# A change to a kernel

A Trainium2 kernel in raw Bass for eight cores. Each change is traced through the code before it is run; then its result is given, and at the end why.

## The inputs

From the reference program:

~~~python
D_MODEL = 1024
BATCH = 8
SEQ = 2048
DEPTH = 1
GDN_HEADS = 8
GDN_HEAD_DIM = 128
GDN_WIDTH = GDN_HEADS * GDN_HEAD_DIM
GDN_CONV = 4
CHUNK = 64
CONV_WIDTH = 1024
SHORT_CONV = 3
MIX_WIDTH = GDN_WIDTH + CONV_WIDTH
EPS = 1e-6
PROJ_SPLITS = (
    3 * GDN_WIDTH,
    GDN_WIDTH,
    GDN_HEADS,
    GDN_HEADS,
    CONV_WIDTH,
    CONV_WIDTH,
    CONV_WIDTH,
    CONV_WIDTH,
)
PROJ_WIDTH = sum(PROJ_SPLITS)
def setup_inputs(seed: int = 0) -> dict:
    key = jax.random.key(seed)
    ks = jax.random.split(key, 12)
    f32 = jnp.float32
    x = jax.random.normal(ks[0], (BATCH, SEQ, D_MODEL), f32)
    norm_in_w = 1.0 + 0.02 * jax.random.normal(ks[1], (DEPTH, D_MODEL), f32)
    w_in = jax.random.normal(ks[2], (DEPTH, D_MODEL, PROJ_WIDTH), f32) * D_MODEL ** -0.5
    conv_qkv_w = jax.random.normal(ks[3], (DEPTH, GDN_CONV, 3 * GDN_WIDTH), f32) * GDN_CONV ** -0.5
    A_log = jnp.log(jax.random.uniform(ks[4], (DEPTH, GDN_HEADS), f32, minval=1.0, maxval=16.0))
    dt = jnp.exp(jax.random.uniform(ks[5], (DEPTH, GDN_HEADS), f32,
                                    minval=math.log(1e-3), maxval=math.log(1e-1)))
    dt_bias = dt + jnp.log(-jnp.expm1(-dt))
    gdn_norm_w = 1.0 + 0.02 * jax.random.normal(ks[6], (DEPTH, GDN_HEAD_DIM), f32)
    conv_w = jax.random.normal(ks[7], (DEPTH, SHORT_CONV, CONV_WIDTH), f32) * SHORT_CONV ** -0.5
    conv_b = 0.01 * jax.random.normal(ks[8], (DEPTH, CONV_WIDTH), f32)
    w_out = jax.random.normal(ks[9], (DEPTH, MIX_WIDTH, D_MODEL), f32) * MIX_WIDTH ** -0.5
    final_norm_w = 1.0 + 0.02 * jax.random.normal(ks[10], (D_MODEL,), f32)
    return {"x": x, "norm_in_w": norm_in_w, "w_in": w_in, "conv_qkv_w": conv_qkv_w,
            "A_log": A_log, "dt_bias": dt_bias, "gdn_norm_w": gdn_norm_w,
            "conv_w": conv_w, "conv_b": conv_b, "w_out": w_out,
            "final_norm_w": final_norm_w}
~~~

## The kernel

This version passes the check below. Parts that the changes do not touch are left out, as marked.

~~~python
import numpy as np
from contextlib import ExitStack
import concourse.bass as bass
import concourse.mybir as mybir
from concourse.bass_utils import run_bass_kernel_spmd
F32 = mybir.dt.float32
BF16 = mybir.dt.bfloat16
F32R = mybir.dt.float32r
AF = mybir.ActivationFunctionType
ALU = mybir.AluOpType
L = 2048
D = 1024
NT = 16
EPS = 1e-6
NEG = -30000.0
NH = 8
NU = NH * 4
NXT = 6
T = 20.0
PROJ = {"k": 0.0, "q": 3.2, "v": 10.8}
CONV = {"k": 6.4, "q": 8.6, "v": 17.6}
Z_AT = 14.0
TURN_K, GRAM, QQ_AT, TURN_V = 11.0, 12.0, 17.2, 26.5
WINDOW = 25.0
SOLVE, BACK, SPREAD = 21.5, 33.0, 41.0
INV = {"Q": 44.6, "QT": 45.2, "Q2": 47.6, "QU": 48.2, "Q2T": 50.2, "Q2W": 52.4, "Q4T": 53.0, "Q4W": 55.8}
SCAN, TILE = 56.0, 5.0
OUT_AT, TURN_O = 87.4, 90.0
T_CONV = NU * T + 100.0
T_OUT = T_CONV + 128 * 2.0 + 10.0
def play(*streams):
    live = []
    for s in streams:
        at = next(s, None)
        if at is not None:
            live.append([at, len(live), s])
    while live:
        first = min(live, key=lambda e: (e[0], e[1]))
        at = next(first[2], None)
        if at is None:
            live.remove(first)
        else:
            first[0] = at
def bank_table():
    uses = []
    for n in range(NU):
        o = T * n
        for s in "kqv":
            uses.append((o + PROJ[s], o + PROJ[s] + 4.1, ("P" + s, n)))
            uses.append((o + CONV[s], o + CONV[s] + 3.2, ("C" + s, n)))
        uses.append((o + Z_AT, o + Z_AT + 4.5, ("Z", n)))
        uses.append((o + TURN_K, o + TURN_K + 1.5, ("KT", n)))
        uses.append((o + GRAM, o + GRAM + 3.4, ("G0", n)))
# ... lines 54 to 75 left out
BANKS = bank_table()
def chain_use(k, j, i):
    u = 12 * k + 3 * j + i
    return 5 + u % 2, u // 2
class Count:
    def __init__(self, sem):
        self.sem = sem
        self.n = 0
    def up(self, instruction):
        self.n += 1
        instruction.then_inc(self.sem, 1)
        return self.n
    def wait(self, engine):
        engine.wait_ge(self.sem, self.n)
def build_nc():
    nc = bass.Bass("TRN2", target_bir_lowering=False)
    def din(name, shape):
        return nc.dram_tensor(name, list(shape), F32, kind="ExternalInput").ap()
# ... lines 94 to 111 left out
    y_d = nc.dram_tensor("y", [L, D], F32, kind="ExternalOutput").ap()
    scr_g = nc.dram_tensor("scr_g", [NU, 512], F32, kind="Internal").ap()
    scr_x = nc.dram_tensor("scr_x", [2, 128, 512], F32, kind="Internal").ap()
    scr_uv = nc.dram_tensor("scr_uv", [2, 32, 512], F32, kind="Internal").ap()
# ... lines 116 to 118 left out
    def sb(name, shape, dt=F32):
        return es.enter_context(nc.sbuf_tensor("s_" + name, list(shape), dt))
    def sbe(name, shape, dt=F32):
        return esE.enter_context(nc.sbuf_tensor("s_" + name, list(shape), dt))
    def sbg(name, shape, dt=F32):
        return esG.enter_context(nc.sbuf_tensor("s_" + name, list(shape), dt))
    def sem(name):
        return es.enter_context(nc.semaphore(name))
# ... lines 127 to 130 left out
    identb = sb("identb", [128, 128], BF16)
    ltri = sb("ltri", [128, 128])
    ones = sb("ones", [128, 128])
    mneg = sb("mneg", [128, 128])
    offm = sb("offm", [128, 128])
    diagm = sb("diagm", [128, 128])
    id16 = sb("id16", [32, 16, 16])
    gnw = sb("gnw", [128, 1])
    cqw = sb("cqw", [128, 96])
# ... lines 140 to 147 left out
    PB = [es.enter_context(nc.psum_tensor(f"p_pb{i}", [128, 512], F32)) for i in range(8)]
# ... lines 149 to 158 left out
    kq = sbg("kq", [128, 4, 2, 512], F32R)
    Vs = sbg("Vs", [128, 3, 4, 128], F32R)
    AQ = sbg("AQ", [128, 4, 4, 128], F32R)
    Xoff = sbg("Xoff", [128, 2, 4, 128], F32R)
    Q1, Q1T, Q2, Q2T, Q4T = (sbg(n, [128, 4, 128], F32R) for n in ("Q1", "Q1T", "Q2", "Q2T", "Q4T"))
    xp = {s: sbg("xp" + s, [128, 515], F32R) for s in "kqv"}
    dg = {s: sbg("dg" + s, [128, 4, 128], F32R) for s in "kqv"}
    vT = sbg("vT", [128, 512], F32R)
    zs = sbg("zs", [128, NT, 128], BF16)
    gc = sbg("gc", [128, 8, NT])
# ... lines 169 to 174 left out
    Grow = [sbg(f"Grow{i}", [128, 512]) for i in range(2)]
    td = sbg("td", [128, 512])
# ... lines 177 to 188 left out
    junk2 = sbg("junk2", [128, 4, 128])
    junk4 = sbg("junk4", [128, 4, 128])
    Xf = sbg("Xf", [128, 4, 128], F32R)
    Xb = sbg("Xb", [32, 16, 16])
    Uw = sbg("Uw", [32, 16, 16])
    tw = sbg("tw", [32, 16, 16])
    UVb = sbg("UVb", [32, 16, 2, 16])
    UVc = sbg("UVc", [128, 4, 2, 16])
    UV = sbg("UV", [128, 2, 4, 128], F32R)
    W = [sbg(f"W{i}", [128, 4, 128], F32R) for i in range(2)]
    Ks = [sbg(f"Ks{i}", [128, 4, 128], F32R) for i in range(4)]
    zt = [sbg(f"zt{i}", [128, 128], F32R) for i in range(2)]
    yv = [sbg(f"yv{i}", [128, 128], F32R) for i in range(2)]
    Sst = [sbg(f"S{i}", [128, 128], F32R) for i in range(2)]
    Ob = [sbg(f"Ob{i}", [128, 4, 128]) for i in range(2)]
    ob = [sbg(f"ob{i}", [128, 4, 128], BF16) for i in range(2)]
    esG.close()
    mixC = sb("mixC", [128, 8, L], BF16)
    Csb = [sb(f"Csb{i}", [128, 512]) for i in range(2)]
# ... lines 208 to 218 left out
    id_in, nw_in, c_sp, c_pool = sem("id_in"), sem("nw_in"), sem("c_sp"), sem("c_pool")
# ... lines 220 to 222 left out
    fn_in = sem("fn_in")
    xr_in = [sem(f"xr_in{i}") for i in range(3)]
    y_out = [sem(f"y_out{i}") for i in range(3)]
    g_out, x_out, xb_in, uv_out, uv_in = (sem(n) for n in ("g_out", "x_out", "xb_in", "uv_out", "uv_in"))
    gr_in = [sem(f"gr_in{i}") for i in range(2)]
    idb_ok, idr_ok, ones_ok, ea_ok = (sem(n) for n in ("idb_ok", "idr_ok", "ones_ok", "ea_ok"))
    sq1_ok, ms1_ok, rs1_ok, hb_ok, hp_full, hTa_ok, hTd_ok = (
        sem(n) for n in ("sq1_ok", "ms1_ok", "rs1_ok", "hb_ok", "hp_full", "hTa_ok", "hTd_ok"))
    bg_mm, bg_ok, beta_ok, dt_ok, sp_ok, g3_ok, gc_mm, gc_ok, gt_mm, gt_ok, ec_all, nec_ok, dl_ok, ed_all = (
        sem(n) for n in ("bg_mm", "bg_ok", "beta_ok", "dt_ok", "sp_ok", "g3_ok", "gc_mm", "gc_ok", "gt_mm", "gt_ok",
                         "ec_all", "nec_ok", "dl_ok", "ed_all"))
    full = [sem(f"b{i}_full") for i in range(8)]
    read = [sem(f"b{i}_read") for i in range(8)]
    tail_ok, dg_ok = sem("tail_ok"), sem("dg_ok")
    td_ok, dm_ok, ec_ok, qc_ok, nk_ok, pk_ok, sk_ok, xoff_ok, uvb_ok, uv_ok, s0_ok, osq_ok, mo_ok, ro_ok, ob_ok = (
        sem(n) for n in ("td_ok", "dm_ok", "ec_ok", "qc_ok", "nk_ok", "pk_ok", "sk_ok", "xoff_ok", "uvb_ok", "uv_ok", "s0_ok",
                         "osq_ok", "mo_ok", "ro_ok", "ob_ok"))
    xp30_ok, acc3_ok, mixc_ok, sq3_ok, ms3_ok, rs3_ok, y_ok = (
        sem(n) for n in ("xp30_ok", "acc3_ok", "mixc_ok", "sq3_ok", "ms3_ok", "rs3_ok", "y_ok"))
    own_act, own_dve, own_pool = sem("own_act"), sem("own_dve"), sem("own_pool")
    N_SP = 16 * 11
    N_POOL = 16
    def blk(tb):
        return slice(tb * 512, (tb + 1) * 512)
    def tok(t):
        return slice(t * 128, (t + 1) * 128)
    def bank(key):
        return PB[BANKS[key][0]]
    def wait_full(h, key):
        b, i = BANKS[key]
        h.wait_ge(full[b], i + 1)
    def wait_read(h, key):
        b, i = BANKS[key]
        h.wait_ge(read[b], i + 1)
    def wait_free(h, key):
        b, i = BANKS[key]
        if i:
            h.wait_ge(read[b], i)
    def filled(key, instruction):
        instruction.then_inc(full[BANKS[key][0]], 1)
    def taken(key, instruction):
        instruction.then_inc(read[BANKS[key][0]], 1)
    def wait_chain_full(h, k, j, i):
        b, c = chain_use(k, j, i)
        h.wait_ge(full[b], c + 1)
    def wait_chain_read(h, k, j, i):
        b, c = chain_use(k, j, i)
        h.wait_ge(read[b], c + 1)
    def wait_chain_free(h, k, j, i):
        b, c = chain_use(k, j, i)
        if c:
            h.wait_ge(read[b], c)
    def wait_state(h, k, j):
        if k % 4 == 0 and j == 0:
            h.wait_ge(s0_ok, k // 4 + 1)
        elif j:
            wait_chain_read(h, k, j - 1, 2)
        else:
            wait_chain_read(h, k - 1, 3, 2)
    with nc.Block() as block:
        @block.sync
        def _(sp):
# ... lines 285 to 300 left out
            def decay_rows(n):
                if n >= 2:
                    yield T * (n - 2) + WINDOW + 1.0
                    sp.wait_ge(ec_ok, n - 1)
                else:
                    yield T * (n - 3)
                sp.dma_start(out=Grow[n % 2][:], in_=scr_g[n:n + 1, :].partition_broadcast(128)).then_inc(gr_in[n % 2], 16)
            def blocks(n):
                s = n % 2
                yield T * n + 16.8
                wait_read(sp, ("G0", n))
                wait_read(sp, ("G1", n))
                sp.dma_start(out=scr_x[s], in_=Xf[:].rearrange("p t n -> p (t n)").bitcast(F32)).then_inc(x_out, 16)
                yield T * n + 18.8
                sp.wait_ge(x_out, 16 * (n + 1))
                for t in range(4):
                    diag = bass.AP(scr_x.tensor, s * 65536 + t * 128, [[16 * 512 + 16, 8], [512, 16], [1, 16]])
                    sp.dma_start(out=Xb[t * 8:(t + 1) * 8], in_=diag).then_inc(xb_in, 16)
                yield T * n + BACK + 0.1
                sp.wait_ge(uvb_ok, n + 1)
                sp.dma_start(out=scr_uv[s], in_=UVb[:].rearrange("p a u b -> p (a u b)")).then_inc(uv_out, 16)
                yield T * n + BACK + 2.2
                sp.wait_ge(uv_out, 16 * (n + 1))
                if n:
                    sp.wait_ge(uv_ok, 2 * n)
                rows = bass.AP(scr_uv.tensor, s * 16384, [[32, 128], [4096, 4], [1, 32]])
                sp.dma_start(out=UVc[:].rearrange("p t u b -> p t (u b)"), in_=rows).then_inc(uv_in, 16)
            play(*[f(n) for n in range(NU) for f in (decay_rows, blocks)])
            wait_read(sp, ("TU", NU - 1))
            sp.dma_start(out=fnwb[:], in_=fnw_d.partition_broadcast(128)).then_inc(fn_in, 16)
            for t in range(2):
                sp.dma_start(out=xr[t][:], in_=x_d[tok(t), :]).then_inc(xr_in[t], 16)
            for t in range(NT):
                if t + 2 < NT:
# ... lines 335 to 343 left out
        def _(pool):
# ... lines 345 to 347 left out
            def load_w(n):
                if 2 <= n <= NH + 1:
                    wait_full(pool, ("Z", 4 * (n - 2) + 3))
                elif n > NH + 1:
                    wait_full(pool, ("c3", 4 * (n - 2 - NH) + 3))
                pool.dma_start(out=wbuf[n % 2][:], in_=wsg_d[n].rearrange("(c p) n -> p c n", p=128)).then_inc(
                    w_in[n % 2], 16)
            def taps(hd, s):
                g = "qkv".index(s) * 8 + hd
                for j in range(4):
                    i = pool.tensor_scalar(out=dg[s][:, j, :], in0=ident[:], scalar1=cqw[:, j * 24 + g:j * 24 + g + 1],
                                           scalar2=1.0, op0=ALU.mult, op1=ALU.mult)
                i.then_inc(dg_ok, 1)
            def heads(n):
                for s in "kqv":
                    yield T * n + CONV[s] + 2.4
                    wait_full(pool, ("C" + s, n))
                    if n % 4 == 3:
                        pool.memset(xp[s][:, 0:3].bitcast(F32), 0.0).then_inc(tail_ok, 1)
                        if n + 1 < NU:
                            taps(n // 4 + 1, s)
                    else:
                        pool.tensor_copy(out=xp[s][:, 0:3], in_=xp[s][:, 512:515].bitcast(F32)).then_inc(tail_ok, 1)
            def weights(n):
                yield T * n + 18.5
                if n % 4 == 3:
                    load_w(n // 4 + 2)
            def decay_matrix(n):
                hd, tg = divmod(n, 4)
                yield T * (n - 1) + 11.4
                pool.wait_ge(gr_in[n % 2], 16 * (n // 2 + 1))
                if n:
                    pool.wait_ge(dm_ok, n)
                else:
                    pool.wait_ge(gc_ok, 2)
                    pool.wait_ge(c_sp, N_SP)
                own.up(pool.tensor_tensor(out=td[:].rearrange("p (t n) -> p t n", t=4),
                                          in0=Grow[n % 2][:].rearrange("p (t n) -> p t n", t=4),
                                          in1=gc[:, hd, 4 * tg:4 * tg + 4].unsqueeze(2).to_broadcast([128, 4, 128]),
                                          op=ALU.subtract))
                yield T * (n - 1) + 11.5
                own.wait(pool)
                pool.tensor_tensor(out=td[:].rearrange("p (t n) -> p t n", t=4), in0=td[:].rearrange("p (t n) -> p t n", t=4),
                                   in1=mneg[:].unsqueeze(1).to_broadcast([128, 4, 128]), op=ALU.add).then_inc(td_ok, 1)
            def gram(n):
                if n % 4 == 0:
                    yield T * n + SCAN - 0.9
                    if n:
                        wait_chain_read(pool, n - 1, 3, 2)
                    pool.memset(Sst[0][:].bitcast(F32), 0.0).then_inc(s0_ok, 1)
            def parts(n):
# ... lines 399 to 401 left out
                if n >= 2:
                    wait_full(pool, ("QT", n - 2))
                pool.tensor_tensor(out=Xoff[:, n % 2, :, :], in0=Xf[:].bitcast(F32),
                                   in1=offm[:].unsqueeze(1).to_broadcast([128, 4, 128]), op=ALU.mult).then_inc(xoff_ok, 1)
                yield T * n + SOLVE
                if n:
                    pool.wait_ge(uv_out, 16 * n)
                own.up(pool.tensor_copy(out=Uw[:], in_=id16[:]))
                pool.wait_ge(xb_in, 64 * (n + 1))
                for i in range(15, 0, -1):
                    yield T * n + SOLVE + 0.75 * (16 - i)
                    own.wait(pool)
                    own.up(pool.tensor_tensor(out=tw[:, 0:i, i:16], in0=Xb[:, 0:i, i:i + 1].to_broadcast([32, i, 16 - i]),
                                              in1=Uw[:, i:i + 1, i:16].to_broadcast([32, i, 16 - i]), op=ALU.mult))
                    own.wait(pool)
                    own.up(pool.tensor_tensor(out=Uw[:, 0:i, i:16], in0=Uw[:, 0:i, i:16], in1=tw[:, 0:i, i:16],
                                              op=ALU.subtract))
                yield T * n + BACK
                own.wait(pool)
                pool.tensor_copy(out=UVb[:, :, 0, :], in_=Uw[:])
                pool.tensor_copy(out=UVb[:, :, 1, :], in_=Uw[:].rearrange("p a b -> p b a")).then_inc(uvb_ok, 1)
            def decayed(n):
                yield T * n + WINDOW + 2.5
                pool.wait_ge(ec_ok, n + 1)
                wait_read(pool, ("Cq", n))
                if n >= 3:
                    pool.wait_ge(full[7], n - 2)
                pool.tensor_tensor(out=qc[n % 3][:], in0=kq[:, n % 4, 1, :].bitcast(F32), in1=Ec[:],
                                   op=ALU.mult).then_inc(qc_ok, 1)
            load_w(0)
            load_w(1)
            pool.wait_ge(c_sp, N_SP)
            pool.wait_ge(id_in, 16)
            for s in "kqv":
                taps(0, s)
                pool.memset(xp[s][:, 0:3].bitcast(F32), 0.0).then_inc(tail_ok, 1)
            play(*[f(n) for n in range(NU) for f in (heads, weights, decay_matrix, gram, parts, decayed)])
            wait_read(pool, ("TU", NU - 1))
            for q4 in range(4):
                pool.dma_start(out=wo[:, q4 * 4:(q4 + 1) * 4, :],
# ... lines 442 to 462 left out
        def _(pe):
# ... lines 464 to 482 left out
            def decays():
                g3f = g3[:].rearrange("p h t -> p (h t)")
                yield 3.0
                pe.wait_ge(c_sp, N_SP)
                pe.wait_ge(ones_ok, 1)
                pe.wait_ge(g3_ok, 8)
                pe.matmul(PB[6][:, 0:128], lhsT=ltri[:], rhs=g3f, start=True, stop=True)
                pe.matmul(PB[6][:, 128:256], lhsT=ones[:], rhs=g3f, start=True, stop=True).then_inc(gc_mm, 1)
                yield 6.0
                pe.wait_ge(gc_ok, 2)
                pe.transpose(out=PB[7][:, 0:128], in_=gc[:].rearrange("p h t -> p (h t)"), identity=ident[:]).then_inc(gt_mm, 1)
            def project(n):
# ... lines 495 to 497 left out
                def projection(s):
                    key = ("P" + s, n)
                    for c in range(8):
                        yield T * n + PROJ[s] + 0.4 * c
                        if c == 0:
                            if s == "k" and tb == 0:
                                pe.wait_ge(w_in[hd % 2], 16 * (hd // 2 + 1))
                            wait_free(pe, key)
                        i = pe.matmul(bank(key)[:, :], lhsT=w[:, c, col[s]:col[s] + 128], rhs=hT[:, c, blk(tb)],
                                      start=(c == 0), stop=(c == 7))
                    filled(key, i)
                def conv(s):
                    key = ("C" + s, n)
                    for j in range(4):
                        yield T * n + CONV[s] + 0.55 * j
                        if j == 0:
                            pe.wait_ge(dg_ok, 3 * hd + "kqv".index(s) + 1)
                            pe.wait_ge(tail_ok, 3 * n + "kqv".index(s) + 1)
                            wait_read(pe, ("P" + s, n))
                            wait_free(pe, key)
                        i = pe.matmul(bank(key)[:, :], lhsT=dg[s][:, j, :], rhs=xp[s][:, j:j + 512], start=(j == 0), stop=(j == 3))
                    filled(key, i)
# ... lines 520 to 530 left out
                        i = pe.matmul(bank(key)[:, tok(tt)], lhsT=hT[:, c, tok(4 * tb + tt)], rhs=w[:, c, 384:512],
                                      start=(c == 0), stop=(c == 7))
                filled(key, i)
                yield from conv("v")
            def gram(n):
                r = n % 4
                yield T * n + TURN_K
                key = ("KT", n)
                wait_read(pe, ("Ck", n))
                wait_free(pe, key)
                for j in range(4):
                    i = pe.matmul(bank(key)[:, tok(j)], lhsT=kq[:, r, 0, tok(j)], rhs=identr[:], start=True, stop=True)
                filled(key, i)
                for half in range(2):
                    yield T * n + GRAM + 0.4 * half
                    key = ("G%d" % half, n)
                    if half == 0:
                        wait_read(pe, ("Cq", n))
                    wait_free(pe, key)
                    for jj in range(2):
                        j = tok(2 * half + jj)
                        i = pe.matmul(bank(key)[:, jj * 256:(jj + 1) * 256].rearrange("p (a n) -> p a n", a=2),
                                      lhsT=kq[:, r, 0, j], rhs=kq[:, r, :, j], start=True, stop=True)
                    filled(key, i)
                yield T * n + QQ_AT
                key = ("QQ", n)
                wait_free(pe, key)
                for j in range(4):
                    i = pe.matmul(bank(key)[:, tok(j)], lhsT=kq[:, r, 1, tok(j)], rhs=kq[:, r, 1, tok(j)], start=True, stop=True)
                filled(key, i)
                yield T * n + TURN_V
                key = ("VT", n)
                wait_read(pe, ("Cv", n))
                wait_free(pe, key)
                for j in range(4):
                    i = pe.matmul(bank(key)[:, tok(j)], lhsT=vT[:, tok(j)], rhs=identr[:], start=True, stop=True)
                filled(key, i)
            def invert(n):
                u, v, xo, w = UV[:, 0, :, :], UV[:, 1, :, :], Xoff[:, n % 2, :, :], W[n % 2]
                def four(name, left, right):
                    wait_free(pe, (name, n))
                    for j in range(4):
                        i = pe.matmul(bank((name, n))[:, tok(j)], lhsT=left[:, j, :], rhs=right[:, j, :], start=True, stop=True)
                    filled((name, n), i)
# ... lines 575 to 600 left out
            def scan(n):
                r = n % 4
                for j in range(4):
# ... lines 604 to 624 left out
                    if j == 0:
                        pe.wait_ge(qc_ok, n + 1)
                        if n:
                            pe.wait_ge(read[7], n)
                    pe.matmul(PB[7][:, tok(j)], lhsT=qc[n % 3][:, tok(j)], rhs=s[:], start=True, stop=False)
                    i = pe.matmul(PB[7][:, tok(j)], lhsT=AQ[:, r, j, :], rhs=yv[j % 2][:], start=False, stop=True)
                i.then_inc(full[7], 1)
            def turn(n):
                yield T * n + TURN_O
                key = ("TU", n)
                pv = bank(key)[:, 0:256].bitcast(BF16)
                pe.wait_ge(ob_ok, n + 1)
                wait_free(pe, key)
                for j in range(4):
                    i = pe.transpose(out=pv[:, tok(j)], in_=ob[n % 2][:, j, :], identity=identb[:])
                filled(key, i)
            play(decays(), *[f(n) for n in range(NU) for f in (project, gram, invert, scan, turn)])
            for c in range(8):
# ... lines 643 to 667 left out
        def _(act):
            own = Count(own_act)
            def squares(t):
                act.wait_ge(x_in[t % NXT], 16 * (t // NXT + 1))
                act.activation(out=junk[:], in_=xt[t % NXT][:], func=AF.Square, accum_out=st1[:, t, 0:1]).then_inc(sq1_ok, 1)
                act.wait_ge(ms1_ok, t + 1)
                own.up(act.activation(out=st1[:, t, 2:3], in_=st1[:, t, 1:2], func=AF.Ln))
                own.wait(act)
                act.activation(out=st1[:, t, 3:4], in_=st1[:, t, 2:3], func=AF.Exp, scale=-0.5).then_inc(rs1_ok, 1)
            def turned_in(t):
                pv = PB[t % 2][:, :].bitcast(BF16).rearrange("p (c n) -> p c n", c=8)
                act.wait_ge(hp_full, t + 1)
                act.copy(out=hT[:, 0:4, tok(t)], in_=pv[:, 0:4, :]).then_inc(hTa_ok, 1)
# ... lines 681 to 712 left out
            def project(n):
                r = n % 4
                def shifted(s):
                    wait_full(act, ("P" + s, n))
                    if n:
                        act.wait_ge(tail_ok, 3 * n + "kqv".index(s) + 1)
                    taken(("P" + s, n), act.copy(out=xp[s][:, 3:515], in_=bank(("P" + s, n))[:, :]))
# ... lines 720 to 737 left out
                if n >= 4:
                    act.wait_ge(ob_ok, n - 3)
                taken(("Z", n), act.activation(out=zs[:, 4 * r:4 * r + 4, :].rearrange("p a n -> p (a n)"),
                                               in_=bank(("Z", n))[:, :], func=AF.Silu))
                yield T * n + CONV["v"] + 2.3
                wait_full(act, ("Cv", n))
                if n:
                    wait_full(act, ("VT", n - 1))
                taken(("Cv", n), act.activation(out=vT[:], in_=bank(("Cv", n))[:, :], func=AF.Silu))
            def window(n):
                h = slice(4 * (n % 4), 4 * (n % 4) + 4)
                o = slice(4 * ((n - 3) % 4), 4 * ((n - 3) % 4) + 4)
                yield T * n + WINDOW if n >= 0 else 12.0
                if 0 <= n < NU:
                    act.wait_ge(nk_ok, 4 * (n + 1))
                    own.up(act.activation(out=sk[:, h], in_=nk[:, h], func=AF.Ln, bias=EPS))
                if n >= 3:
                    act.wait_ge(mo_ok, n - 2)
                    own.up(act.activation(out=ro[:, o], in_=mo[:, o], func=AF.Ln))
                if 0 <= n < NU:
                    own.wait(act)
                    act.activation(out=sk[:, h], in_=sk[:, h], func=AF.Exp, scale=0.5).then_inc(sk_ok, 1)
                if n >= 3:
                    own.wait(act)
                    act.activation(out=ro[:, o], in_=ro[:, o], func=AF.Exp, scale=-0.5).then_inc(ro_ok, 1)
                if n + 1 < NU:
                    act.wait_ge(td_ok, n + 2)
                    if n >= 1:
                        wait_read(act, ("G1", n - 1))
                    act.activation(out=Dm[(n + 1) % 2][:], in_=td[:], func=AF.Exp).then_inc(dm_ok, 1)
                if 0 <= n < NU:
                    act.wait_ge(gr_in[n % 2], 16 * (n // 2 + 1))
                    if n:
                        act.wait_ge(qc_ok, n)
                    act.activation(out=Ec[:], in_=Grow[n % 2][:], func=AF.Exp).then_inc(ec_ok, 1)
            def invert(n):
                for name, tile, at in (("Q", Q1, INV["Q"] + 0.8), ("QT", Q1T, INV["QT"] + 0.8), ("Q2", Q2, INV["Q2"] + 0.8),
                                       ("Q2T", Q2T, INV["Q2T"] + 0.7), ("Q4T", Q4T, INV["Q4T"] + 0.7)):
                    yield T * n + at
                    wait_full(act, (name, n))
                    taken((name, n), act.copy(out=tile[:].rearrange("p t n -> p (t n)"), in_=bank((name, n))[:, :]))
            def scan(n):
                r = n % 4
                for j in range(4):
# ... lines 782 to 784 left out
                    act.wait_ge(pk_ok, n + 1)
                    act.mul(out=yv[j % 2][:], in_=PB[b][:, 0:128], mul=pk[:, 4 * r + j:4 * r + j + 1]).then_inc(read[b], 1)
                yield T * n + SCAN + 20.0
                act.wait_ge(read[7], n + 1)
                for j in range(4):
                    act.activation(out=junk2[:, j, :], in_=Ob[n % 2][:, j, :], func=AF.Square,
                                   accum_out=so[:, 4 * r + j:4 * r + j + 1]).then_inc(osq_ok, 1)
            def turned(n):
                hd, tg = divmod(n, 4)
                yield T * n + TURN_O + 0.6
                wait_full(act, ("TU", n))
                taken(("TU", n), act.mul(out=mixT[:, hd, blk(tg)], in_=bank(("TU", n))[:, 0:256].bitcast(BF16), mul=gnw[:, 0:1]))
            play(*[window(n) for n in range(-1, NU + 3)], *[f(n) for n in range(NU) for f in (project, invert, scan, turned)])
# ... lines 798 to 819 left out
        def _(dve):
# ... lines 821 to 824 left out
            def squares(t):
                dve.wait_ge(sq1_ok, t + 1)
                dve.tensor_scalar(out=st1[:, t, 1:2], in0=st1[:, t, 0:1], scalar1=1.0 / D, scalar2=EPS, op0=ALU.mult,
                                  op1=ALU.add).then_inc(ms1_ok, 1)
            def turned_in(t):
                pv = PB[t % 2][:, :].bitcast(BF16).rearrange("p (c n) -> p c n", c=8)
                dve.wait_ge(hTa_ok, t + 1)
                dve.tensor_copy(out=hT[:, 4:8, tok(t)], in_=pv[:, 4:8, :]).then_inc(hTd_ok, 1)
# ... lines 833 to 923 left out
                dve.wait_ge(sk_ok, n + 1)
                taken(key, dve.tensor_tensor(out=Vs[:, n % 3, :, :], in0=bank(key)[:, :].rearrange("p (t n) -> p t n", t=4),
                                             in1=sk[:, h].unsqueeze(2).to_broadcast([128, 4, 128]), op=ALU.mult))
            def spread(n):
                for u in (1, 0):
                    yield T * n + SPREAD + 0.7 * (1 - u)
                    dve.wait_ge(uv_in, 16 * (n + 1))
                    if n:
                        wait_read(dve, ("QU", n - 1))
                    dve.tensor_tensor(out=UV[:, u, :, :].rearrange("p t (b n) -> p t b n", b=8),
                                      in0=UVc[:, :, u, :].unsqueeze(2).to_broadcast([128, 4, 8, 16]),
                                      in1=diagm[:].rearrange("p (b n) -> p b n", b=8).unsqueeze(1).to_broadcast([128, 4, 8, 16]),
                                      op=ALU.mult).then_inc(uv_ok, 1)
            def invert(n):
                w = W[n % 2][:].rearrange("p t n -> p (t n)")
                for name in ("QU", "Q2W", "Q4W"):
                    yield T * n + INV[name] + 0.7
                    wait_full(dve, (name, n))
                    if name == "QU":
                        taken((name, n), dve.tensor_tensor(out=w, in0=UV[:, 0, :, :].rearrange("p t n -> p (t n)").bitcast(F32),
                                                           in1=bank((name, n))[:, :], op=ALU.subtract))
                    else:
                        wait_read(dve, ("QU" if name == "Q2W" else "Q2W", n))
                        taken((name, n), dve.tensor_tensor(out=w, in0=w.bitcast(F32), in1=bank((name, n))[:, :], op=ALU.add))
            def scan(n):
                hd, r = divmod(n, 4)
                h = slice(4 * r, 4 * r + 4)
                for j in range(4):
# ... lines 952 to 958 left out
                    dve.scalar_tensor_tensor(out=zt[j % 2][:], in0=PB[b][:, 0:128], scalar=nec[:, hd, t:t + 1],
                                             in1=Vs[:, n % 3, j, :].bitcast(F32), op0=ALU.mult, op1=ALU.add).then_inc(read[b], 1)
                    yield at + 3.8
                    b, _ = chain_use(n, j, 2)
# ... lines 963 to 966 left out
                    dve.scalar_tensor_tensor(out=Sst[(t + 1) % 2][:], in0=Sst[t % 2][:].bitcast(F32), scalar=egl[:, hd, t:t + 1],
                                             in1=PB[b][:, 0:128], op0=ALU.mult, op1=ALU.add).then_inc(read[b], 1)
                yield T * n + SCAN + 19.2
                dve.wait_ge(full[7], n + 1)
                if n >= 2:
                    dve.wait_ge(ob_ok, n - 1)
                dve.tensor_copy(out=Ob[n % 2][:].rearrange("p t n -> p (t n)"), in_=PB[7][:, :]).then_inc(read[7], 1)
                yield T * n + SCAN + 22.5
                dve.wait_ge(osq_ok, 4 * (n + 1))
                own.wait(dve)
                dve.scalar_tensor_tensor(out=mo[:, h], in0=so[:, h], scalar=1.0 / 128, in1=eq[:, h], op0=ALU.mult,
                                         op1=ALU.add).then_inc(mo_ok, 1)
                yield T * n + OUT_AT
                dve.wait_ge(ro_ok, n + 1)
                wait_read(dve, ("Z", n))
                if n >= 2:
                    wait_full(dve, ("TU", n - 2))
                for j in range(4):
                    i = dve.scalar_tensor_tensor(out=ob[n % 2][:, j, :], in0=Ob[n % 2][:, j, :],
                                                 scalar=ro[:, 4 * r + j:4 * r + j + 1], in1=zs[:, 4 * r + j, :], op0=ALU.mult,
                                                 op1=ALU.mult)
                i.then_inc(ob_ok, 1)
            play(*[f(n) for n in range(NU) for f in (gram, spread, invert, scan)])
            for n in range(32):
                c, tb = divmod(n, 4)
                a = n % 2
# ... lines 993 to 1029 left out
_NC_CACHE = {}
def _host_layout(inputs):
# ... lines 1032 to 1034 left out
    for hd in range(8):
# ... lines 1036 to 1042 left out
    cqw = np.ascontiguousarray(np.asarray(inputs["conv_qkv_w"][0], dtype=f).reshape(4, 24, 128).transpose(2, 0, 1)).reshape(128, 96)
# ... lines 1044 to 1048 left out
    mneg = np.where(i[None, :] >= i[:, None], 0.0, NEG).astype(f)
    offm = (i[None, :] // 16 > i[:, None] // 16).astype(f)
    diagm = (i[None, :] // 16 == i[:, None] // 16).astype(f)
    id16 = np.tile(np.eye(16, dtype=f).reshape(1, 256), (32, 1))
    common = dict(
        wsg=wsg, wsm=wsm, wout=np.ascontiguousarray(inputs["w_out"][0], dtype=f),
        cqw=cqw, cw=cw, cb=cb,
# ... lines 1056 to 1063 left out
def kernel(**inputs):
    x = np.asarray(inputs["x"], dtype=np.float32)
    common = _host_layout(inputs)
    if "nc" not in _NC_CACHE:
        _NC_CACHE["nc"] = build_nc()
    nc = _NC_CACHE["nc"]
    in_maps = [dict(common, x=np.ascontiguousarray(x[b])) for b in range(8)]
    res = run_bass_kernel_spmd(nc, in_maps, core_ids=list(range(8)))
    return np.stack([np.asarray(r["y"], dtype=np.float32) for r in res.results], axis=0)
~~~

## The check

Each version is built for the chip and then run in the instruction-level simulator with its race detector on. The run must end, and the outputs must be finite and agree with the reference within bounds. A version can fail by a data race, a semaphore race, a deadlock, NaN or inf, wrong values, a read of memory that it has not written, or a refusal by the build. The simulator fills memory that was never written with NaN and refuses most reads of bytes that still belong to an earlier tile.

## Change 1, to the kernel above

~~~diff
--- before.py
+++ after.py
@@ -18,13 +18,13 @@
 NXT = 6
 T = 20.0
 PROJ = {"k": 0.0, "q": 3.2, "v": 10.8}
-CONV = {"k": 6.4, "q": 8.6, "v": 17.6}
+CONV = {"k": 6.4, "q": 8.6, "v": 16.0}
 Z_AT = 14.0
 TURN_K, GRAM, QQ_AT, TURN_V = 11.0, 12.0, 17.2, 26.5
 WINDOW = 25.0
-SOLVE, BACK, SPREAD = 21.5, 33.0, 41.0
-INV = {"Q": 44.6, "QT": 45.2, "Q2": 47.6, "QU": 48.2, "Q2T": 50.2, "Q2W": 52.4, "Q4T": 53.0, "Q4W": 55.8}
-SCAN, TILE = 56.0, 5.0
+SOLVE, BACK, SPREAD = 21.5, 37.5, 45.0
+INV = {"Q": 49.1, "QT": 49.7, "Q2": 52.1, "QU": 52.7, "Q2T": 54.7, "Q2W": 56.9, "Q4T": 57.5, "Q4W": 60.3}
+SCAN, TILE = 60.0, 5.0
 OUT_AT, TURN_O = 87.4, 90.0
 T_CONV = NU * T + 100.0
 T_OUT = T_CONV + 128 * 2.0 + 10.0
@@ -47,7 +47,8 @@
         o = T * n
         for s in "kqv":
             uses.append((o + PROJ[s], o + PROJ[s] + 4.1, ("P" + s, n)))
-            uses.append((o + CONV[s], o + CONV[s] + 3.2, ("C" + s, n)))
+            if s != "v":
+                uses.append((o + CONV[s], o + CONV[s] + 3.2, ("C" + s, n)))
         uses.append((o + Z_AT, o + Z_AT + 4.5, ("Z", n)))
         uses.append((o + TURN_K, o + TURN_K + 1.5, ("KT", n)))
         uses.append((o + GRAM, o + GRAM + 3.4, ("G0", n)))
@@ -161,8 +162,9 @@
     AQ = sbg("AQ", [128, 4, 4, 128], F32R)
     Xoff = sbg("Xoff", [128, 2, 4, 128], F32R)
     Q1, Q1T, Q2, Q2T, Q4T = (sbg(n, [128, 4, 128], F32R) for n in ("Q1", "Q1T", "Q2", "Q2T", "Q4T"))
-    xp = {s: sbg("xp" + s, [128, 515], F32R) for s in "kqv"}
-    dg = {s: sbg("dg" + s, [128, 4, 128], F32R) for s in "kqv"}
+    xp = {s: sbg("xp" + s, [128, 515], F32 if s == "v" else F32R) for s in "kqv"}
+    dg = {s: sbg("dg" + s, [128, 4, 128], F32R) for s in "kq"}
+    cv = sbg("cv", [128, 512])
     vT = sbg("vT", [128, 512], F32R)
     zs = sbg("zs", [128, NT, 128], BF16)
     gc = sbg("gc", [128, 8, NT])
@@ -189,10 +191,9 @@
     junk2 = sbg("junk2", [128, 4, 128])
     junk4 = sbg("junk4", [128, 4, 128])
     Xf = sbg("Xf", [128, 4, 128], F32R)
-    Xb = sbg("Xb", [32, 16, 16])
-    Uw = sbg("Uw", [32, 16, 16])
+    Xb = [sbg(f"Xb{i}", [32, 16, 16]) for i in range(2)]
     tw = sbg("tw", [32, 16, 16])
-    UVb = sbg("UVb", [32, 16, 2, 16])
+    UVb = [sbg(f"UVb{i}", [32, 16, 2, 16]) for i in range(2)]
     UVc = sbg("UVc", [128, 4, 2, 16])
     UV = sbg("UV", [128, 2, 4, 128], F32R)
     W = [sbg(f"W{i}", [128, 4, 128], F32R) for i in range(2)]
@@ -200,8 +201,8 @@
     zt = [sbg(f"zt{i}", [128, 128], F32R) for i in range(2)]
     yv = [sbg(f"yv{i}", [128, 128], F32R) for i in range(2)]
     Sst = [sbg(f"S{i}", [128, 128], F32R) for i in range(2)]
-    Ob = [sbg(f"Ob{i}", [128, 4, 128]) for i in range(2)]
-    ob = [sbg(f"ob{i}", [128, 4, 128], BF16) for i in range(2)]
+    Ob = sbg("Ob", [128, 4, 128])
+    ob = sbg("ob", [128, 4, 128], BF16)
     esG.close()
     mixC = sb("mixC", [128, 8, L], BF16)
     Csb = [sb(f"Csb{i}", [128, 512]) for i in range(2)]
@@ -233,7 +234,7 @@
                          "ec_all", "nec_ok", "dl_ok", "ed_all"))
     full = [sem(f"b{i}_full") for i in range(8)]
     read = [sem(f"b{i}_read") for i in range(8)]
-    tail_ok, dg_ok = sem("tail_ok"), sem("dg_ok")
+    tail_ok, dg_ok, cv_ok, vt_ok = (sem(n) for n in ("tail_ok", "dg_ok", "cv_ok", "vt_ok"))
     td_ok, dm_ok, ec_ok, qc_ok, nk_ok, pk_ok, sk_ok, xoff_ok, uvb_ok, uv_ok, s0_ok, osq_ok, mo_ok, ro_ok, ob_ok = (
         sem(n) for n in ("td_ok", "dm_ok", "ec_ok", "qc_ok", "nk_ok", "pk_ok", "sk_ok", "xoff_ok", "uvb_ok", "uv_ok", "s0_ok",
                          "osq_ok", "mo_ok", "ro_ok", "ob_ok"))
@@ -312,14 +313,16 @@
                 wait_read(sp, ("G1", n))
                 sp.dma_start(out=scr_x[s], in_=Xf[:].rearrange("p t n -> p (t n)").bitcast(F32)).then_inc(x_out, 16)
                 yield T * n + 18.8
+                if n >= 2:
+                    sp.wait_ge(uvb_ok, n - 1)
                 sp.wait_ge(x_out, 16 * (n + 1))
                 for t in range(4):
                     diag = bass.AP(scr_x.tensor, s * 65536 + t * 128, [[16 * 512 + 16, 8], [512, 16], [1, 16]])
-                    sp.dma_start(out=Xb[t * 8:(t + 1) * 8], in_=diag).then_inc(xb_in, 16)
-                yield T * n + BACK + 0.1
+                    sp.dma_start(out=Xb[s][t * 8:(t + 1) * 8], in_=diag).then_inc(xb_in, 16)
+                yield T * n + BACK + 1.7
                 sp.wait_ge(uvb_ok, n + 1)
-                sp.dma_start(out=scr_uv[s], in_=UVb[:].rearrange("p a u b -> p (a u b)")).then_inc(uv_out, 16)
-                yield T * n + BACK + 2.2
+                sp.dma_start(out=scr_uv[s], in_=UVb[s][:].rearrange("p a u b -> p (a u b)")).then_inc(uv_out, 16)
+                yield T * n + BACK + 4.0
                 sp.wait_ge(uv_out, 16 * (n + 1))
                 if n:
                     sp.wait_ge(uv_ok, 2 * n)
@@ -360,11 +363,14 @@
                 i.then_inc(dg_ok, 1)
             def heads(n):
                 for s in "kqv":
-                    yield T * n + CONV[s] + 2.4
-                    wait_full(pool, ("C" + s, n))
+                    yield T * n + (20.0 if s == "v" else CONV[s] + 2.4)
+                    if s == "v":
+                        pool.wait_ge(cv_ok, 4 * (n + 1))
+                    else:
+                        wait_full(pool, ("C" + s, n))
                     if n % 4 == 3:
                         pool.memset(xp[s][:, 0:3].bitcast(F32), 0.0).then_inc(tail_ok, 1)
-                        if n + 1 < NU:
+                        if n + 1 < NU and s != "v":
                             taps(n // 4 + 1, s)
                     else:
                         pool.tensor_copy(out=xp[s][:, 0:3], in_=xp[s][:, 512:515].bitcast(F32)).then_inc(tail_ok, 1)
@@ -372,23 +378,6 @@
                 yield T * n + 18.5
                 if n % 4 == 3:
                     load_w(n // 4 + 2)
-            def decay_matrix(n):
-                hd, tg = divmod(n, 4)
-                yield T * (n - 1) + 11.4
-                pool.wait_ge(gr_in[n % 2], 16 * (n // 2 + 1))
-                if n:
-                    pool.wait_ge(dm_ok, n)
-                else:
-                    pool.wait_ge(gc_ok, 2)
-                    pool.wait_ge(c_sp, N_SP)
-                own.up(pool.tensor_tensor(out=td[:].rearrange("p (t n) -> p t n", t=4),
-                                          in0=Grow[n % 2][:].rearrange("p (t n) -> p t n", t=4),
-                                          in1=gc[:, hd, 4 * tg:4 * tg + 4].unsqueeze(2).to_broadcast([128, 4, 128]),
-                                          op=ALU.subtract))
-                yield T * (n - 1) + 11.5
-                own.wait(pool)
-                pool.tensor_tensor(out=td[:].rearrange("p (t n) -> p t n", t=4), in0=td[:].rearrange("p (t n) -> p t n", t=4),
-                                   in1=mneg[:].unsqueeze(1).to_broadcast([128, 4, 128]), op=ALU.add).then_inc(td_ok, 1)
             def gram(n):
                 if n % 4 == 0:
                     yield T * n + SCAN - 0.9
@@ -404,22 +393,22 @@
                 pool.tensor_tensor(out=Xoff[:, n % 2, :, :], in0=Xf[:].bitcast(F32),
                                    in1=offm[:].unsqueeze(1).to_broadcast([128, 4, 128]), op=ALU.mult).then_inc(xoff_ok, 1)
                 yield T * n + SOLVE
-                if n:
-                    pool.wait_ge(uv_out, 16 * n)
-                own.up(pool.tensor_copy(out=Uw[:], in_=id16[:]))
+                x, u = Xb[n % 2], UVb[n % 2][:, :, 0, :]
+                if n >= 2:
+                    pool.wait_ge(uv_out, 16 * (n - 1))
+                own.up(pool.tensor_copy(out=u, in_=id16[:]))
                 pool.wait_ge(xb_in, 64 * (n + 1))
                 for i in range(15, 0, -1):
-                    yield T * n + SOLVE + 0.75 * (16 - i)
+                    yield T * n + SOLVE + (16 - i)
                     own.wait(pool)
-                    own.up(pool.tensor_tensor(out=tw[:, 0:i, i:16], in0=Xb[:, 0:i, i:i + 1].to_broadcast([32, i, 16 - i]),
-                                              in1=Uw[:, i:i + 1, i:16].to_broadcast([32, i, 16 - i]), op=ALU.mult))
+                    own.up(pool.tensor_tensor(out=tw[:, 0:i, i:16], in0=x[:, 0:i, i:i + 1].to_broadcast([32, i, 16 - i]),
+                                              in1=u[:, i:i + 1, i:16].to_broadcast([32, i, 16 - i]), op=ALU.mult))
                     own.wait(pool)
-                    own.up(pool.tensor_tensor(out=Uw[:, 0:i, i:16], in0=Uw[:, 0:i, i:16], in1=tw[:, 0:i, i:16],
+                    own.up(pool.tensor_tensor(out=u[:, 0:i, i:16], in0=u[:, 0:i, i:16], in1=tw[:, 0:i, i:16],
                                               op=ALU.subtract))
                 yield T * n + BACK
                 own.wait(pool)
-                pool.tensor_copy(out=UVb[:, :, 0, :], in_=Uw[:])
-                pool.tensor_copy(out=UVb[:, :, 1, :], in_=Uw[:].rearrange("p a b -> p b a")).then_inc(uvb_ok, 1)
+                pool.tensor_copy(out=UVb[n % 2][:, :, 1, :], in_=u.rearrange("p a b -> p b a")).then_inc(uvb_ok, 1)
             def decayed(n):
                 yield T * n + WINDOW + 2.5
                 pool.wait_ge(ec_ok, n + 1)
@@ -433,9 +422,10 @@
             pool.wait_ge(c_sp, N_SP)
             pool.wait_ge(id_in, 16)
             for s in "kqv":
-                taps(0, s)
+                if s != "v":
+                    taps(0, s)
                 pool.memset(xp[s][:, 0:3].bitcast(F32), 0.0).then_inc(tail_ok, 1)
-            play(*[f(n) for n in range(NU) for f in (heads, weights, decay_matrix, gram, parts, decayed)])
+            play(*[f(n) for n in range(NU) for f in (heads, weights, gram, parts, decayed)])
             wait_read(pool, ("TU", NU - 1))
             for q4 in range(4):
                 pool.dma_start(out=wo[:, q4 * 4:(q4 + 1) * 4, :],
@@ -511,7 +501,7 @@
                     for j in range(4):
                         yield T * n + CONV[s] + 0.55 * j
                         if j == 0:
-                            pe.wait_ge(dg_ok, 3 * hd + "kqv".index(s) + 1)
+                            pe.wait_ge(dg_ok, 2 * hd + "kq".index(s) + 1)
                             pe.wait_ge(tail_ok, 3 * n + "kqv".index(s) + 1)
                             wait_read(pe, ("P" + s, n))
                             wait_free(pe, key)
@@ -531,7 +521,6 @@
                         i = pe.matmul(bank(key)[:, tok(tt)], lhsT=hT[:, c, tok(4 * tb + tt)], rhs=w[:, c, 384:512],
                                       start=(c == 0), stop=(c == 7))
                 filled(key, i)
-                yield from conv("v")
             def gram(n):
                 r = n % 4
                 yield T * n + TURN_K
@@ -560,7 +549,7 @@
                 filled(key, i)
                 yield T * n + TURN_V
                 key = ("VT", n)
-                wait_read(pe, ("Cv", n))
+                pe.wait_ge(vt_ok, n + 1)
                 wait_free(pe, key)
                 for j in range(4):
                     i = pe.matmul(bank(key)[:, tok(j)], lhsT=vT[:, tok(j)], rhs=identr[:], start=True, stop=True)
@@ -636,7 +625,7 @@
                 pe.wait_ge(ob_ok, n + 1)
                 wait_free(pe, key)
                 for j in range(4):
-                    i = pe.transpose(out=pv[:, tok(j)], in_=ob[n % 2][:, j, :], identity=identb[:])
+                    i = pe.transpose(out=pv[:, tok(j)], in_=ob[:, j, :], identity=identb[:])
                 filled(key, i)
             play(decays(), *[f(n) for n in range(NU) for f in (project, gram, invert, scan, turn)])
             for c in range(8):
@@ -739,11 +728,11 @@
                     act.wait_ge(ob_ok, n - 3)
                 taken(("Z", n), act.activation(out=zs[:, 4 * r:4 * r + 4, :].rearrange("p a n -> p (a n)"),
                                                in_=bank(("Z", n))[:, :], func=AF.Silu))
-                yield T * n + CONV["v"] + 2.3
-                wait_full(act, ("Cv", n))
+                yield T * n + 19.9
+                act.wait_ge(cv_ok, 4 * (n + 1))
                 if n:
                     wait_full(act, ("VT", n - 1))
-                taken(("Cv", n), act.activation(out=vT[:], in_=bank(("Cv", n))[:, :], func=AF.Silu))
+                act.activation(out=vT[:], in_=cv[:], func=AF.Silu).then_inc(vt_ok, 1)
             def window(n):
                 h = slice(4 * (n % 4), 4 * (n % 4) + 4)
                 o = slice(4 * ((n - 3) % 4), 4 * ((n - 3) % 4) + 4)
@@ -787,7 +776,7 @@
                 yield T * n + SCAN + 20.0
                 act.wait_ge(read[7], n + 1)
                 for j in range(4):
-                    act.activation(out=junk2[:, j, :], in_=Ob[n % 2][:, j, :], func=AF.Square,
+                    act.activation(out=junk2[:, j, :], in_=Ob[:, j, :], func=AF.Square,
                                    accum_out=so[:, 4 * r + j:4 * r + j + 1]).then_inc(osq_ok, 1)
             def turned(n):
                 hd, tg = divmod(n, 4)
@@ -924,6 +913,32 @@
                 dve.wait_ge(sk_ok, n + 1)
                 taken(key, dve.tensor_tensor(out=Vs[:, n % 3, :, :], in0=bank(key)[:, :].rearrange("p (t n) -> p t n", t=4),
                                              in1=sk[:, h].unsqueeze(2).to_broadcast([128, 4, 128]), op=ALU.mult))
+            def conv_v(n):
+                hd = n // 4
+                for j in (3, 2, 1, 0):
+                    yield T * n + CONV["v"] + 0.9 * (3 - j)
+                    w = cqw[:, j * 24 + 16 + hd:j * 24 + 17 + hd]
+                    if j == 3:
+                        wait_read(dve, ("Pv", n))
+                        dve.wait_ge(tail_ok, 3 * n + 3)
+                        if n:
+                            dve.wait_ge(vt_ok, n)
+                        dve.tensor_scalar(out=cv[:], in0=xp["v"][:, 3:515], scalar1=w, scalar2=None, op0=ALU.mult).then_inc(cv_ok, 1)
+                    else:
+                        dve.wait_ge(cv_ok, 4 * n + 3 - j)
+                        dve.scalar_tensor_tensor(out=cv[:], in0=xp["v"][:, j:j + 512], scalar=w, in1=cv[:], op0=ALU.mult,
+                                                 op1=ALU.add).then_inc(cv_ok, 1)
+            def decay_matrix(n):
+                hd, tg = divmod(n, 4)
+                yield T * (n - 1) + 11.4
+                dve.wait_ge(gr_in[n % 2], 16 * (n // 2 + 1))
+                if n:
+                    dve.wait_ge(dm_ok, n)
+                for j in range(4):
+                    i = dve.scalar_tensor_tensor(out=td[:, tok(j)], in0=Grow[n % 2][:, tok(j)],
+                                                 scalar=gc[:, hd, 4 * tg + j:4 * tg + j + 1], in1=mneg[:], op0=ALU.subtract,
+                                                 op1=ALU.add)
+                i.then_inc(td_ok, 1)
             def spread(n):
                 for u in (1, 0):
                     yield T * n + SPREAD + 0.7 * (1 - u)
@@ -968,9 +983,9 @@
                                              in1=PB[b][:, 0:128], op0=ALU.mult, op1=ALU.add).then_inc(read[b], 1)
                 yield T * n + SCAN + 19.2
                 dve.wait_ge(full[7], n + 1)
-                if n >= 2:
-                    dve.wait_ge(ob_ok, n - 1)
-                dve.tensor_copy(out=Ob[n % 2][:].rearrange("p t n -> p (t n)"), in_=PB[7][:, :]).then_inc(read[7], 1)
+                if n:
+                    dve.wait_ge(ob_ok, n)
+                dve.tensor_copy(out=Ob[:].rearrange("p t n -> p (t n)"), in_=PB[7][:, :]).then_inc(read[7], 1)
                 yield T * n + SCAN + 22.5
                 dve.wait_ge(osq_ok, 4 * (n + 1))
                 own.wait(dve)
@@ -979,14 +994,14 @@
                 yield T * n + OUT_AT
                 dve.wait_ge(ro_ok, n + 1)
                 wait_read(dve, ("Z", n))
-                if n >= 2:
-                    wait_full(dve, ("TU", n - 2))
-                for j in range(4):
-                    i = dve.scalar_tensor_tensor(out=ob[n % 2][:, j, :], in0=Ob[n % 2][:, j, :],
+                if n:
+                    wait_full(dve, ("TU", n - 1))
+                for j in range(4):
+                    i = dve.scalar_tensor_tensor(out=ob[:, j, :], in0=Ob[:, j, :],
                                                  scalar=ro[:, 4 * r + j:4 * r + j + 1], in1=zs[:, 4 * r + j, :], op0=ALU.mult,
                                                  op1=ALU.mult)
                 i.then_inc(ob_ok, 1)
-            play(*[f(n) for n in range(NU) for f in (gram, spread, invert, scan)])
+            play(*[f(n) for n in range(NU) for f in (conv_v, gram, decay_matrix, spread, invert, scan)])
             for n in range(32):
                 c, tb = divmod(n, 4)
                 a = n % 2
~~~

### Trace

1. Hunks in order.
   - Constants: CONV v 17.6→16.0; BACK, SPREAD, INV +4 to +4.5; SCAN 60.0.
   - bank_table: no "Cv" use.
   - Buffers: xp["v"] F32, dg["v"] gone, `cv` new, Xb and UVb doubled, Uw gone, Ob and ob single.
   - Semaphores: `cv_ok`, `vt_ok` added; `xb_in` stays single.
   - SP: Xb[s]/UVb[s], `uvb_ok` wait for n>=2, later issue times.
   - Pool: heads wait `cv_ok` for v, no v taps, decay_matrix gone, solve runs in UVb.
   - PE: `dg_ok` counts 2 per head, conv("v") gone, VT waits `vt_ok`.
   - ACT: SiLU reads `cv`.
   - DVE: conv_v and decay_matrix added, single Ob/ob waits.

2. Space per partition: cv +2 KiB, dg["v"] −2, Xb +1, Uw −1, UVb +2, Ob −2, ob −1. The net is −1 KiB, so space is no issue.

3. conv_v, operands and counts. `tensor_scalar` and `scalar_tensor_tensor` read fp32 SBUF with a [P,1] pointer from cqw, which is legal on VectorE. The column `j*24 + 16 + hd` equals the old `g = 2*8+hd`. cqw's load is covered, because Pool waits `c_sp` before the memsets that raise `tail_ok`. In-engine read-after-write: j=2,1,0 wait `cv_ok` 4n+1, 4n+2, 4n+3; the Trainium skill's VectorE page says such a dependency needs a semaphore, and it is there.

4. conv_v, reuse. Does anything overwrite xp["v"] early? Pool writes the tail only after `pool.wait_ge(cv_ok, 4 * (n + 1))`; ACT's next shifted write waits `tail_ok` 3n+6 for trip n+1, raised by that Pool write. `cv` is overwritten only after `dve.wait_ge(vt_ok, n)`; vT only after VT n−1 is full. PE's VT waits `vt_ok` n+1. These are closed.

5. `dg_ok`: the start gives k=1, q=2; heads(3) gives 3 and 4; conv at hd=1 waits 3 and 4, at hd=7 waits 15 and 16. Taps still follow `wait_full` on Ck or Cq. The counts agree.

6. decay_matrix lost `gc_ok` and `c_sp` at n=0. Are gc and mneg ready? It waits `gr_in[0]` at 16. Grow comes from scr_g, whose values descend from PE's gc transpose; PE there waits `gc_ok` 2, and before the first matmul `c_sp`. The scr_g store and its wait are left out, so the SP link is unseen; the rest orders gc and mneg before the read. td is reused after `dm_ok` n. `Grow - gc + mneg` equals the old two operations. Grow[n%2] is refilled after `ec_ok`, and ACT waited `td_ok` for that slot earlier, so DVE's read is covered.

7. Could decay_matrix on DVE deadlock? Trip 1 (nominal 11.4) needs `dm_ok` 1 from window(−1) at 12.0 on ACT, which needs `td_ok` 1 from trip 0. Trip 2 (31.4) needs `dm_ok` 2 from window(0) at 25. Trip 31 (611.4) needs 31, at 605. The printed ACT work before 12.0 needs no later DVE item; part of project and gram is left out.

8. Single Ob and ob. Ob(n) at Tn+79.2 waits `ob_ok` n, raised by output n−1 at Tn+67.4. ob(n) at Tn+87.4 waits TU n−1, issued at Tn+70. `mo` at Tn+82.5 precedes window(n+3) at Tn+85. No reuse or order problem.

9. Solve in UVb. For n>=2 Pool waits `uv_out` 16(n−1), the store of n−2; SP waits each store before issuing the next, so the count is exact. tw is guarded by `own.wait`. u is written in place elementwise, and the transposed copy follows `own.wait`. UVb is ordered.

10. Xb bytes. Xb[s] is refilled for n>=2 after `uvb_ok` n−1, the solve of n−2 that read that slot. The slot's old readers are therefore closed. The semaphore is a separate question.

11. `xb_in` is one count for both slots. Pool waits `xb_in, 64 * (n + 1)`. Can trip n+1's loads raise it before trip n's have landed? In the old version SP order held this: the `uvb_ok` n+1 wait stood at Tn+33.1, before the loads of n+1 at Tn+38.8, and solve n could raise `uvb_ok` only after its `xb_in` wait. Now that wait stands at Tn+37.5+1.7 = Tn+39.2, after those loads.

12. First trips: SP issues four loads of Xb[0] at 18.8 without waiting for them, then at 36.8 stores Xf(1). At 38.8 `n >= 2` is false for n=1, so it waits only `x_out` 32 and issues four loads of Xb[1], all on `xb_in`. The first `uvb_ok` wait is at 39.2. Middle trip n=10: the loads wait `uvb_ok` 9, solve 8, while Pool's wait of trip 9 (640) has no order before them. Last trip 31: `uvb_ok` 30, and trip 30's wait for 1984 may still be open.

13. Does another path order Pool's wait of n before the loads of n+1? `x_out` n+1 needs Xf(n+1), hence G0/G1 of n+1. Those lean on Pool through `tail_ok` from heads(n) at up to Tn+20.0; Xoff(n) also precedes the solve at Tn+21.5. All of these sit in Pool's queue before the `xb_in` wait. Pool's later items, decayed(n) at Tn+27.5 and heads(n+1) k at Tn+28.8, serve window(n+1) at Tn+45 and unit n+2. SP's `ec_ok` n+1 needs `qc_ok` n, decayed(n−1) at Tn+7.5. Spread(n−1) at Tn+25 concerns solve n−1. No printed line closes it; parts of DVE gram and Pool parts are left out, but neither can depend on solve n without a count such as `uvb_ok` n+1, and no printed wait of that kind exists.

14. The consequence: eight loads on one semaphore can be in flight together. The Trainium skill's DMA page states that completion is not FIFO per issuing engine, and that with two DMAs in flight on one semaphore a wait can pass on the later one's early engine completions. Thus 64 at trip 0 can be met by increments from Xb[1]'s loads while part of Xb[0] is missing. Nominal timing leaves about 20 units, so values would probably be right in a run; the missing order stays on every schedule.

15. Remaining: `uv_in` is issued after `uv_ok` 2n, so it stays serial; scr_x and scr_uv reuse two trips apart lies behind the later `uvb_ok` and `uv_ok` waits. In bank_table a hidden use of "Cv" cannot be judged.

16. Weighing: the conv, decay and single-buffer moves close on printed waits. The fault is the `xb_in` wait, which increments of two trips can meet; it is already present at trips 0 and 1. The unordered Xb read is its consequence. The forecast is a semaphore race report.

Verdict before the run: it fails with a semaphore race (chance of passing: 14 in 100).

### Result

The version failed with a semaphore race.

~~~text
SemaphoreRace: SP (I-104) increments semaphore 125:xb_in from 64 to 80 and is not ordered after Pool (I-703)'s wait for it >= 64, which can be met by SP (I-94) (incremented it to 16), SP (I-95) (incremented it to 32), SP (I-96) (incremented it to 48), SP (I-97) (incremented it to 64) and also by SP (I-95) (incremented it to 32), SP (I-96) (incremented it to 48), SP (I-97) (incremented it to 64) and this update: on hardware the wait may pass after either.
~~~

## Trying a fix

Step 11 found this fault, and step 12 its first case. I-94 to I-97 are trip 0's loads, I-104 trip 1's first, and I-703 Pool's wait for 64. A repair must count each slot's loads apart, so trips 0 and 1 may still overlap.

~~~diff
--- before.py
+++ after.py
@@ -225,5 +225,6 @@
     xr_in = [sem(f"xr_in{i}") for i in range(3)]
     y_out = [sem(f"y_out{i}") for i in range(3)]
-    g_out, x_out, xb_in, uv_out, uv_in = (sem(n) for n in ("g_out", "x_out", "xb_in", "uv_out", "uv_in"))
+    g_out, x_out, uv_out, uv_in = (sem(n) for n in ("g_out", "x_out", "uv_out", "uv_in"))
+    xb_in = [sem(f"xb_in{i}") for i in range(2)]
     gr_in = [sem(f"gr_in{i}") for i in range(2)]
     idb_ok, idr_ok, ones_ok, ea_ok = (sem(n) for n in ("idb_ok", "idr_ok", "ones_ok", "ea_ok"))
@@ -319,5 +320,5 @@
                 for t in range(4):
                     diag = bass.AP(scr_x.tensor, s * 65536 + t * 128, [[16 * 512 + 16, 8], [512, 16], [1, 16]])
-                    sp.dma_start(out=Xb[s][t * 8:(t + 1) * 8], in_=diag).then_inc(xb_in, 16)
+                    sp.dma_start(out=Xb[s][t * 8:(t + 1) * 8], in_=diag).then_inc(xb_in[s], 16)
                 yield T * n + BACK + 1.7
                 sp.wait_ge(uvb_ok, n + 1)
@@ -398,5 +399,5 @@
                     pool.wait_ge(uv_out, 16 * (n - 1))
                 own.up(pool.tensor_copy(out=u, in_=id16[:]))
-                pool.wait_ge(xb_in, 64 * (n + 1))
+                pool.wait_ge(xb_in[n % 2], 64 * (n // 2 + 1))
                 for i in range(15, 0, -1):
                     yield T * n + SOLVE + (16 - i)
~~~

Slot n % 2 receives 64 per use, so trips 0 and 1 both wait for 64 on different semaphores and trips 30 and 31 for 1024. Trip n+2's loads follow `uvb_ok` n+1, which Pool raises after its wait of trip n. `uv_out` and `cv_ok` stay ordered by their printed waits. One semaphore is added and no space. What remains is a fault hidden behind this one, in the left-out scan or gram waits. Chance of passing: 85 in 100.

The patched version passed the check.

The pass confirms the cause and cures the fault in the simulator; the patched version was not run on a chip. It gives up no overlap. "A repair must count each slot's loads apart" is too strong: a count that Pool raises right after its `xb_in` wait, waited for by SP before the next loads, would also order them. So would a wait by SP itself for `64 * (n + 1)` on the single `xb_in` before it issues the loads of trip n+1, since those increments then follow the ones that Pool's wait counts.

## Why change 1 failed

The deciding rule has its ground in the Trainium skill's DMA page: with two DMAs in flight on one semaphore, a wait for the earlier one's count can be met by the later one's increments; the page's advice against that is one semaphore per in-flight slot. In the passing kernel the single `Xb` also had a single count, protected by `sp.wait_ge(uvb_ok, n + 1)` at 33.1, before the next loads. That page reports stale data on trn2 for two DMAs in flight on one semaphore, so this kernel could read stale data on a chip; no run here shows such a read.

The trace in hindsight. The forecast was right. Steps 12 and 14 decided it and hold. The numbers recount: 33.1, 38.8, 39.2; waits 640 and 1984; `dg_ok` up to 16; net space −1 KiB.

Step 13 rested on left-out lines of DVE gram and Pool parts; its closing claim was partly a guess, since any Pool count raised after the `xb_in` wait would also carry the order. The message settles it for trips 0 and 1. Steps 6, 7 and 15 also leaned on unseen lines; the pass of the patched version settles them for the simulator only.

To carry over. When a buffer filled by DMA is doubled and the wait that serialised its loads moves later, check whether both slots' loads still share one completion semaphore; if they do, either give each slot its own or order the later loads after the wait on the earlier count or after the increments which that wait counts. Confirm the same order between one slot's successive loads.
